# A change to a kernel

A Trainium2 kernel in raw Bass. Each change is traced through the code before it is run; then its result is given, and at the end why.

## The inputs

From the reference program:

~~~python
D_MODEL = 2048
BATCH = 1
SEQ = 256
DEPTH = 1
MEM_LEN = 256
N_BRANCH = 4
MIX_WIDTH = D_MODEL // 4
NSA_HEAD_DIM = 64
NSA_HEADS = MIX_WIDTH // NSA_HEAD_DIM
NSA_KV_GROUPS = 2
NSA_GQA = NSA_HEADS // NSA_KV_GROUPS
NSA_N_BRANCH = 3
NSA_CMP_LEN = 32
NSA_CMP_STRIDE = 16
NSA_SEL_BLOCK = 64
NSA_N_SEL = 16
NSA_WINDOW = 512
NSA_Q_BLOCK = 128
NSA_FORCE_SCORE = 1e6
HGRN_HEAD_DIM = 128
HGRN_HEADS = MIX_WIDTH // HGRN_HEAD_DIM
HGRN_CHUNK = 64
HGRN_F_MIN = 1e-6
POOL_WINDOWS = (2, 4, 8, 16)
POOL_GROUPS = 4
POOL_GROUP_DIM = MIX_WIDTH // POOL_GROUPS
SG_CHUNK = 128
SG_HEADS = 4
SG_HEAD_DIM = MIX_WIDTH // SG_HEADS
X_HEADS = 4
X_HEAD_DIM = 128
X_WIDTH = X_HEADS * X_HEAD_DIM
D_FF = 5632
CONV_WIDTH = 3
LN_EPS = 1e-5
NEG_INF = -1e30
DEEPNORM_ALPHA = (2 * DEPTH) ** 0.25
DEEPNORM_BETA = (8 * DEPTH) ** -0.25
W_IN_COLS = sum(IN_SPLITS)
N_MEM = 256
MLSTM_WIDTH = D_MODEL // 2
MLSTM_HEADS = 4
MLSTM_HEAD_DIM = MLSTM_WIDTH // MLSTM_HEADS
MLSTM_CHUNK = 64
def setup_inputs(seed=0):
    out = dict(first_inputs(seed))
    for name, value in second_inputs(seed + 1).items():
        if name != "x":
            out[name + "_2"] = value
    return out
def setup_inputs(seed=0):
    import zlib
    import numpy as np
    out = dict(_drawn_inputs(seed))
    spreads = {}
    factors = {'nsa_cmp_pos': 2.89,
     'hgrn_norm_g': 6.471,
     'pool_scale': 4.862,
     'sg_ln_g': 8.0,
     'sg_ln_b': 8.0,
     'sg_b': 5.568,
     'mem_ln_g': 8.0,
     'mem_ln_b': 7.231,
     'ffn_conv_b': 8.0,
     'conv_b_2': 8.0,
     'mh_g_2': 8.0,
     'rel_bias_2': 3.138}
    for name, (base, spread) in spreads.items():
        noise = np.random.default_rng([zlib.crc32(name.encode()), seed]).standard_normal(out[name].shape)
        drawn = base * np.exp(spread * noise) if base else spread * noise
        out[name] = jnp.asarray(drawn.astype(out[name].dtype))
    for name, factor in factors.items():
        out[name] = (out[name] * factor).astype(out[name].dtype)
    return out
~~~

## The kernel

This version passes the check below. Parts that the changes do not touch are left out, as marked.

~~~python
import itertools
from contextlib import ExitStack, contextmanager
import numpy as np
import concourse.bass as bass
from concourse import mybir
F32 = mybir.dt.float32
F32R = mybir.dt.float32r
ALU = mybir.AluOpType
ACT = mybir.ActivationFunctionType
AX = mybir.AxisListType.X
P = 128
T = 256
NT = T // P
D = 2048
DC = D // P
CB = 4
UNIT = CB * P
SLOTS = 4
NB = D // UNIT
FF = 5632
FC = FF // P
FB = FF // UNIT
ALPHA = 2.0 ** 0.25
EPS = 1e-5
NEG = -1e30
FAR = 1e35
MIX = 512
C_Q, C_KV, C_HG, C_POOL, C_SG, C_MERGE = 0, 512, 1304, 3352, 3864, 4888
C2_GATE, C2_DQ = 4096, 4104
NCMP = 15
REL = 32
SKEW = 384
STAGES = [("nsa_q", 4), ("nsa_kv", 8), ("xmem", 8), ("hgrn", 16), ("pool", 4), ("sgu", 8), ("gates", 64), ("merge", 16),
          ("mix_out", 16), ("xq", 4), ("xo", 4), ("ffn_in", 8 * FB), ("ffn_out", 4 * FB),
          ("gates2", 1), ("mlstm", 16), ("mlstm1", 16), ("dilated", 24), ("out2", 16), ("x2", 48), ("xo2", 16),
          ("ffn2_in", 8 * FB), ("ffn2_out", 4 * FB)]
BASE, _n = {}, 0
for _name, _u in STAGES:
    BASE[_name] = _n
# ... lines 40 to 45 stand in the diff
T_BLOCK = [("T", 0, UNIT, h, h * UNIT) for h in range(NT)]
KV1_COLS, GATE_COLS, SPARSE_GATES = 280, 8, 24
KV1_BLOCK = [("F", 0, P, 0, 0), ("F", P, P, 0, T), ("F", 2 * P, SPARSE_GATES, 0, 2 * T)]
def part_of(unit):
    if BASE["nsa_kv"] + CB <= unit < BASE["xmem"]:
        return slice(0, CB), slice(0, KV1_COLS)
    if unit == GATE_UNIT:
        return slice(0, 1), slice(0, DC * GATE_COLS)
    return slice(0, CB), slice(0, UNIT)
ROWS = [(0, "lb", 4), (0, "pool_scale", 4), (0, "sg_b", 4),
        (0, "cw0", FC), (0, "cw1", FC), (0, "cb2", DC),
        (1, "cw2", FC), (1, "cb", FC),
        (2, "c2w0", DC), (2, "c2w1", DC), (2, "c2w2", DC), (2, "c2w3", DC)]
ROW_TILES = 3
ROW_AT, ROW_N = {}, [0] * ROW_TILES
for _t, _name, _r in ROWS:
    ROW_AT[_name] = (_t, ROW_N[_t])
    ROW_N[_t] += _r
def shape_tables():
    p = np.arange(P)[:, None]
    u = np.arange(2 * P)[None, :]
    dist = P + p - u
    ident = np.eye(P)
    tri = (p <= np.arange(P)[None, :]) * 1.0
    ones = np.ones((P, P))
    core = np.concatenate([ident, tri, ones], 1)
# ... lines 72 to 93 left out
    at, n = {}, 0
    for k, v in parts.items():
        at[k] = (n, n + v.shape[1])
# ... lines 97 to 101 left out
    def at(self, key, k=1):
        self.n[key] = self.n.get(key, 0) + k
        return self.n[key] + self.off.get(key, 0)
# ... lines 105 to 116 left out
class Shadow:
    def __init__(self, first, end, blocks):
        self.first, self.end, self.blocks = BASE[first], BASE[end], blocks
        self.ends = list(itertools.accumulate(UNITS_OF[kind] for kind, _ in blocks))
# ... lines 121 to 131 left out
def two_blocks(nc, a, tables, out):
    tab_at, _ = shape_tables()
    ctx = ExitStack()
    with ctx:
        def place(name, at, shape, dt=F32):
# ... lines 137 to 139 left out
        def sem(name):
            return ctx.enter_context(nc.semaphore(name))
        KB = 1024
        W0 = 16512
        wraw = place("wraw", W0, [P, SLOTS, CB, UNIT])
        whi = place("whi", W0 + 32 * KB, [P, SLOTS, CB, UNIT], F32R)
        wlo = place("wlo", W0 + 64 * KB, [P, SLOTS, CB, UNIT], F32R)
# ... lines 147 to 156 left out
        res = place("res", Z0, [P, DC, T])
# ... lines 158 to 187 left out
        m_k = place("m_k", Y1 + 10 * KB, [P, 4, T])
# ... lines 189 to 239 left out
        l_tab = place("l_tab", Y1 + 18 * KB, [P, 2 * P])
        l_s = place("l_s", Y1 + 19 * KB, [P, 2, T])
        l_gate = place("l_gate", Y1 + 21 * KB, [P, NT, 8])
        l_gb = place("l_gb", Y1 + 21 * KB + 128, [P, 8])
        l_gt = place("l_gt", Y1 + 8 * KB, [GATE_COLS, T])
        l_lf = place("l_lf", Y1 + 21 * KB + 256, [P, NT, 4])
        l_cum = place("l_cum", Y1 + 21 * KB + 512, [P, NT, 4])
        l_i = place("l_i", Y1 + 21 * KB + 640, [P, NT, 4])
        l_e = place("l_e", Y1 + 21 * KB + 768, [P, NT, 4])
        l_a = place("l_a", Y1, [P, 4, T])
        l_b = place("l_b", Y1 + 4 * KB, [P, 4, T])
        l_pt = place("l_pt", Y1 + 8 * KB, [P, NT, 2 * P])
        l_h = place("l_h", Y1 + 10 * KB, [P, MIX])
        BIAS_HEADS = [(0, 4), (4, 2), (6, 2)]
        b_vec = [place(f"b_vec{n}", X0 + 16 * KB if n == 0 else Y1 + 24 * KB, [P, heads, SKEW])
                 for n, (_, heads) in enumerate(BIAS_HEADS)]
        b_hot = place("b_hot", Y1 + 22 * KB, [REL, SKEW])
        b_rel = place("b_rel", Y1 + 23 * KB + 512, [REL, 8])
        ps = ctx.enter_context(nc.psum_tensor("ps", [P, 8 * 512], F32))
        PC = 2048
        PT_ = 3072
        PO = 3584
        TURN_AT = (PT_, PC)
        FLIP_AT = (PT_, PO, PC)
        kv_dram = nc.dram_tensor("kv_dram", [2, P, 4 * T], F32)
        gate_dram = nc.dram_tensor("gate_dram", [4, NB, P, 4 * T], F32)
        kept_dram = nc.dram_tensor("kept_dram", [P, NB, NT, UNIT], F32)
        bias_dram = nc.dram_tensor("bias_dram", [8, P, SKEW], F32)
        loaded = [sem(f"loaded{j}") for j in range(SLOTS)]
        first_half = [sem(f"first_half{h}") for h in range(2)]
        first_high = sem("first_high")
        first_low = sem("first_low")
        pos_in = sem("pos_in")
        hi_done = sem("hi_done")
        lo_done = sem("lo_done")
        unit_done = sem("unit_done")
        block_saved = sem("block_saved")
        tokens_in = [sem(f"tokens_in{q}") for q in range(NB)]
        memory_in = [sem(f"memory_in{q}") for q in range(NB)]
        kv_out = sem("kv_out")
        kv_in = sem("kv_in")
        operand = sem("operand")
        core_in = sem("core_in")
        params_in = sem("params_in")
        params_turned = sem("params_turned")
        small_in = sem("small_in")
        dve_step = sem("dve_step")
        tokens_again = [sem(f"tokens_again{q}") for q in range(NB)]
        gains_in = sem("gains_in")
        normed = sem("normed")
        flipped = sem("flipped")
        high_ready = sem("high_ready")
        kept_out = sem("kept_out")
        kept_in = sem("kept_in")
        piece_ready = sem("piece_ready")
        result_ready = sem("result_ready")
        shifted = sem("shifted")
        mapped = sem("mapped")
        left_ready = sem("left_ready")
# ... lines 299 to 337 left out
        def paired(x):
            return x.rearrange("p k (j h e) -> p k j h e", j=4, h=2)
        def apart(x):
            return x.rearrange("p k (h j e) -> p k h j e", j=4, h=2)
# ... lines 342 to 346 left out
        def rows(w, r0, c0, cols=UNIT):
            return w[r0:r0 + UNIT, c0:c0 + cols].rearrange("(k p) n -> p k n", p=P)
        win, win2 = a["w_in"][0], a["w_in_2"][0]
# ... lines 350 to 365 left out
        def _(sp):
            w = Walk()
            def load(src, cols=UNIT, chunks=CB):
                g = w.at("unit")
                slot = (w.n["unit"] - 1) % SLOTS
                if w.n["unit"] > SLOTS:
                    sp.wait_ge(lo_done, g - SLOTS)
                sp.dma_start(wraw[:, slot, 0:chunks, 0:cols], src).then_inc(loaded[slot], 16)
            def column(mat, c0, cols=UNIT, k=D, r0=0):
                for u in range(k // UNIT):
                    load(rows(mat, r0 + u * UNIT, c0, cols), cols)
            def narrow_unit(src):
                g = w.at("unit")
                slot = (w.n["unit"] - 1) % SLOTS
                sp.wait_ge(lo_done, g - SLOTS)
                sp.dma_start(narrow(wraw[:, slot]), src.rearrange("(k p) n -> p k n", p=P)).then_inc(loaded[slot], 16)
            def narrow_column(mat, c0):
                for half in range(2):
                    for u in range(2):
                        narrow_unit(mat[u * 2 * UNIT:(u + 1) * 2 * UNIT, c0 + half * T:c0 + half * T + T])
            def tokens(dst, src, landed, which=range(NB)):
                for q in which:
                    sp.dma_start(dst[:, q], src.rearrange("(n p) d -> p n d", p=P)[:, :, q * UNIT:(q + 1) * UNIT]
                                 ).then_inc(landed[q], 16)
            def features(dst, src, landed, which=range(NB)):
# ... lines 391 to 402 stand in the diff
            column(win, C_KV + UNIT, KV1_COLS)
            narrow_column(a["xattn_k"][0], 0)
            column(a["xattn_v"][0], 0)
            for j in range(4):
                (narrow_column if j < 2 else column)(win, C_HG + j * MIX)
            narrow_column(win, C_POOL)
            column(win, C_SG)
            column(win, C_SG + MIX)
            for n in range(4):
                for cb in range(NB):
                    column(win, C_MERGE + n * D + cb * UNIT)
            for n in range(4):
                for cb in range(NB):
                    load(wb[n, :, cb * UNIT:(cb + 1) * UNIT].rearrange("(k p) n -> p k n", p=P))
            def square(mat):
                with sp.Fori(0, NB // 2) as i, w.loop(i, 0, NB // 2, {"unit": 8}):
                    for cb in range(2):
                        for u in range(4):
                            load(mat[u * UNIT:(u + 1) * UNIT, bass.ds(i * 2 * UNIT + cb * UNIT, UNIT)]
                                 .rearrange("(k p) n -> p k n", p=P))
            def ffn(gate, gate_c, up, up_c, down):
                with sp.Fori(0, FB) as i, w.loop(i, 0, FB, {"unit": 8}):
                    for mat, c0 in ((gate, gate_c), (up, up_c)):
                        for u in range(4):
                            load(mat[u * UNIT:(u + 1) * UNIT, bass.ds(i * UNIT + c0, UNIT)]
                                 .rearrange("(k p) n -> p k n", p=P))
                with sp.Fori(0, FB) as i, w.loop(i, 0, FB, {"unit": 4}):
                    for cb in range(NB):
                        load(down[bass.ds(i * UNIT, UNIT), cb * UNIT:(cb + 1) * UNIT]
                             .rearrange("(k p) n -> p k n", p=P))
            sp.wait_ge(unit_done, BASE["merge"])
# ... lines 434 to 439 left out
            for g in range(2):
                for c0 in (0, 1024, 2048, 3072):
                    (narrow_column if g and c0 < 2048 else column)(win2, c0 + g * UNIT)
                    if g + c0 == 0:
                        load(a["gates_2"], DC * GATE_COLS, 1)
# ... lines 445 to 447 left out
            for units in ((0, 1, 2), (3,)):
                for cb in range(2):
                    for u in units:
                        load(rows(a["w_out_2"][0], u * UNIT, cb * UNIT))
            column(a["w_out_2"][0], 2 * UNIT)
            sp.wait_ge(piece_ready, pieces("mixed2"))
            features(mem2, a["mem_2_features"], tokens_in)
# ... lines 455 to 458 left out
            with sp.Fori(1, 4) as i, w.loop(i, 1, 3, {"unit": 12}):
                for name in ("xk_2", "xv_2", "xq_2"):
                    mat = a[name][0]
                    for u in range(4):
                        if name == "xv_2":
                            load(mat[u * UNIT:(u + 1) * UNIT, bass.ds(i * UNIT, UNIT)]
                                 .rearrange("(k p) n -> p k n", p=P))
                        else:
                            r = u % 2 * 2 * UNIT
                            narrow_unit(mat[r:r + 2 * UNIT, bass.ds(i * UNIT + u // 2 * T, T)])
            for units in ((0, 1, 2), (3,)):
                for cb in range(2):
                    for u in units:
                        load(rows(a["xo_2"][0], u * UNIT, cb * UNIT))
            column(a["xo_2"][0], 2 * UNIT)
            column(a["xo_2"][0], 3 * UNIT)
            ffn(a["w1_2"][0], 0, a["w3_2"][0], 0, a["w2_2"][0])
            assert w.n["unit"] == UNITS
            for h in range(NT):
                for q in range(NB):
                    sp.wait_ge(answer_ready, NB * h + q + 1)
                    sp.dma_start(out[0, h * P:h * P + P, q * UNIT:(q + 1) * UNIT], tok[:, q, h, :]).then_inc(out_done, 16)
            sp.wait_ge(out_done, 16 * NT * NB)
        @block.scalar
        def _(act):
            w = Walk()
            def hi(n):
                for _ in range(n):
                    g = w.at("unit")
                    slot = (w.n["unit"] - 1) % SLOTS
                    act.wait_ge(loaded[slot], w.at(f"slot{slot}", 16))
                    if w.n["unit"] > SLOTS:
                        act.wait_ge(unit_done, g - SLOTS)
# ... lines 492 to 503 stand in the diff
                    slot = w.at("unit") - 1
                    act.wait_ge(loaded[slot], w.at(f"slot{slot}", 16))
                    for h in range(2):
                        x = act.activation(paired(whi[:, slot])[:, :, :, h, :], apart(wraw[:, slot])[:, :, h, :, :], ACT.Copy)
                    x.then_inc(hi_done, 1)
            def small(dst, src):
                act.dma_start(dst, src).then_inc(small_in, 16)
            def mapping(*ins):
                act.wait_ge(shifted, w.at("shifted"))
                for n, (dst, src, fn) in enumerate(ins):
                    x = act.activation(dst, src, fn)
                    if n == len(ins) - 1:
                        x.then_inc(mapped, 1)
            def save_turned(dst, src):
                act.wait_ge(turned, w.at("turned"))
                act.activation(dst, src, ACT.Copy).then_inc(turned_saved, 1)
            def gains_for(name):
                act.dma_start(gain_t[name][:, :], norm_w[name][0].partition_broadcast(P)).then_inc(gains_in, 16)
                act.dma_start(bias_t[name][:, :], norm_w[name][1].partition_broadcast(P)).then_inc(gains_in, 16)
            def high(dst, q, bank):
                act.wait_ge(flipped, w.at("flipped"))
                act.activation(dst[:, 4 * q:4 * q + 4, :], ps[:, bank:bank + 1024].rearrange("p (s t) -> p s t", s=4),
                               ACT.Copy).then_inc(high_ready, 1)
            def high_of(dst, src, q, landed):
                act.wait_ge(tokens_in[q], landed)
                c = slice(CB * q, CB * q + CB)
                act.activation(dst[:, c, :], src[:, c, :], ACT.Copy).then_inc(high_ready, 1)
# ... lines 531 to 542 left out
            def tile_high(dst, i):
# ... lines 544 to 546 left out
                act.activation(dst[:, 4 * q:4 * q + 4, h * P:h * P + P],
                               ps[:, bank:bank + UNIT].rearrange("p (s t) -> p s t", s=4), ACT.Copy).then_inc(high_ready, 1)
# ... lines 549 to 552 left out
                hi(1)
                tile_high(dst, 2)
                tile_deviation(1)
                hi(1)
                tile_high(dst, 3)
                hi(1)
                for i in range(4, 8):
                    tile_high(dst, i)
            at_unit = [behind_sparse.first]
            gates = [0]
            def fill(shadow, k):
                hi(min(at_unit[0] + SLOTS, shadow.end) - w.n["unit"])
                while shadow is behind_sparse and gates[0] < (at_unit[0] - BASE["gates"]) // CB:
                    save_gates()
                at_unit[0] = shadow.upto(at_unit[0], k)
            def save_gates():
                n = gates[0]
                if n:
                    act.wait_ge(gate_spilled, 16 * n)
                act.wait_ge(unit_done, BASE["gates"] + CB * (n + 1))
                act.activation(g_out[:, :], pair(FIRST_GATE + n), ACT.Sigmoid).then_inc(gate_done, 1)
                act.wait_ge(gate_done, n + 1)
                act.dma_start(gate_dram[n // NB, n % NB], g_out[:, :]).then_inc(gate_spilled, 16)
                gates[0] += 1
            act.dma_start(core[:, :], tab("core")).then_inc(core_in, 16)
            high_of(act_h, res, 0, 16)
# ... lines 579 to 585 stand in the diff
            deviation()
            hi(2)
            for q in range(NB):
                high(alt_h, q, side(q))
                hi(1)
            for t, name, r in ROWS:
                at = ROW_AT[name][1]
                src = a["sg_b"][0] if name == "sg_b" else prow_src[name].rearrange("(c p) -> c p", p=P)
                act.dma_start(prow[at:at + r, t, :], src).then_inc(params_in, 16)
            act.wait_ge(piece_ready, pieces("memory"))
            for g in range(2):
                act.dma_start(n_pos[64 * g:64 * g + 64], a["cmp_pos_rows"]).then_inc(pos_in, 16)
            small(n_tab[:, :], tab("nsa"))
            for g in range(2):
                small(n_w[64 * g:64 * g + 64], a["cmp_w_rows"])
            hi(5)
            mapping((n_gate[:, :, :], n_gate[:, :, :], ACT.Sigmoid))
            hi(3)
            for j, x in enumerate((m_k, m_v)):
                act.wait_ge(block_saved, 5 + j)
                act.dma_start(kv_dram[j], x[:, :, :].rearrange("p a b -> p (a b)")).then_inc(kv_out, 16)
            fill(behind_sparse, 2)
            fill(behind_sparse, 1)
            for g in range(2):
                for qt in range(NT):
                    for br in range(3):
# ... lines 612 to 671 left out
            def ffn(ahead, following):
                per = {"unit": 8, "silu": 1, **{f"slot{s}": 32 for s in range(4)}}
                def save_half(dst, bank, done):
                    act.wait_ge(unit_done, done)
                    x = ps[:, bank:bank + 2048].rearrange("p (s two t) -> p s two t", s=CB, two=2)
                    act.activation(dst[:, :, :], x[:, :, 1, :], ACT.Copy).then_inc(half_saved, 1)
# ... lines 678 to 687 left out
                with act.Fori(0, FB - 3) as i, w.loop(i, 0, FB - 3, {"unit": 4, **{f"slot{s}": 16 for s in range(4)}}):
# ... lines 689 to 708 left out
            act.activation(x_s[1][:, :, :], both[:, :, 1, :], ACT.Copy).then_inc(half_saved, 1)
# ... lines 710 to 718 left out
            def save_bias(n, bank):
# ... lines 720 to 723 left out
                act.activation(b_vec[n][:, :, :], ps[:, bank:bank + heads * 512].rearrange("p (h n) -> p h n", n=512)[:, :, 0:SKEW],
                               ACT.Copy).then_inc(bias_saved, 1)
# ... lines 726 to 743 left out
            for g in range(2):
# ... lines 745 to 749 left out
                q, k, _, o = l_in[g]
# ... lines 751 to 800 left out
            for head in range(4):
                hi(4)
                mapping((x2_s[:, :, :], x2_s[:, :, :], ACT.Exp))
                hi(3 if head < 3 else 2)
                save_turned(x2_pt[:, :], ps[:, PT_:PT_ + 512])
                if head < 3:
                    hi(5)
            act.wait_ge(piece_ready, pieces("xb"))
            gains_for("x5")
            hi(11)
            norm_apart(act_h)
            ffn(0, "y")
            for h in range(NT):
                mapping((rstd[:, h:h + 1], rstd[:, h:h + 1], ACT.Sqrt))
            assert w.n["unit"] == UNITS
        @block.tensor
        def _(pe):
            w = Walk()
            def products(parts, units, hi, lo, bank, chunk=0, fresh=True, last=True, first_of=None,
                         begin=0, turning=None):
                for u in range(begin, units):
                    if turning:
                        name, plan = turning
                        for q in plan[u]:
                            flip(name, q)
                    if first_of:
# ... lines 827 to 839 stand in the diff
                            begun.add(at // 512)
                            stop = last and u == units - 1 and k == CB - 1
                            kc = chunk + u * CB + k
                            for n, (wt, op) in enumerate(((whi, hi), (whi, lo), (wlo, hi))):
                                wk = wt[:, slot, k, c:c + width]
                                if kind == "F":
                                    x = op[:, kc, :]
                                    o = ps[0:width, bank + at:bank + at + T]
                                    ins = pe.matmul(o, wk, x, start=first and n == 0, stop=stop and n == 2,
                                                    skip_group_check=True)
                                else:
                                    x = op[:, kc, h * P:h * P + P]
                                    o = ps[:, bank + at:bank + at + width]
                                    ins = pe.matmul(o, x, wk, start=first and n == 0, stop=stop and n == 2,
                                                    skip_group_check=True)
                    ins.then_inc(unit_done, 1)
            def double(bank, units, hi, first_of=None, turning=None):
                for u in range(units):
                    if turning:
                        for q in turning[1][u]:
                            flip(turning[0], q)
                    if first_of:
                        pe.wait_ge(piece_ready, pieces(first_of, u + 1))
                    n = w.at("unit")
                    pe.wait_ge(hi_done, n)
                    slot = (w.n["unit"] - 1) % SLOTS
                    for k in range(CB):
                        for s in range(CB):
                            mm(ps[:, bank + s * UNIT:bank + s * UNIT + 2 * T], whi[:, slot, k, s * P:s * P + P],
                               hi[:, CB * u + k, :, :], u + k == 0, False)
                    pe.wait_ge(lo_done, n)
                    for k in range(CB):
                        for s in range(CB):
                            x = mm(ps[:, bank + s * UNIT:bank + s * UNIT + T], wlo[:, slot, k, s * P:s * P + P],
                                   hi[:, CB * u + k, 0, :], False, u + 1 == units and k + 1 == CB)
                    x.then_inc(unit_done, 1)
            def narrow_products(units, hi, bank, first_of=None, begin=0):
                for u in range(begin, units):
                    pe.wait_ge(lo_done, w.at("unit"))
                    slot = (w.n["unit"] - 1) % SLOTS
                    wh, wl = narrow(whi[:, slot]), narrow(wlo[:, slot])
# ... lines 881 to 889 left out
            def narrow_column(hi=act_h, first_of=None):
                for half in range(2):
                    b = w.at("block")
                    pe.wait_ge(block_saved, b - 2)
                    narrow_products(2, hi, ((w.n["block"] - 1) % 2) * 1024, first_of if half == 0 else None)
# ... lines 895 to 902 left out
            def gate_columns():
# ... lines 904 to 906 left out
                pe.wait_ge(lo_done, w.at("unit"))
                slot = (w.n["unit"] - 1) % SLOTS
                for kc in range(DC):
                    for n, (wt, op) in enumerate(((whi, act_h), (whi, act_l), (wlo, act_h))):
                        ins = mm(ps[0:GATE_COLS, bank:bank + T], wt[:, slot, 0, kc * GATE_COLS:(kc + 1) * GATE_COLS],
# ... lines 912 to 955 left out
            def tile_unit(unit, h, hi, lo, bank, chunk, first, last):
                slot = (unit - 1) % SLOTS
                for k in range(CB):
                    for n, (wt, op) in enumerate(((whi, hi), (whi, lo), (wlo, hi))):
                        x = mm(ps[:, bank + h * UNIT:bank + h * UNIT + UNIT], op[:, chunk + k, h * P:h * P + P], wt[:, slot, k, :],
# ... lines 961 to 963 left out
            def stay_warm(bank, n):
                for _ in range(n):
# ... lines 966 to 1098 left out
            def last_column(name, hi, lo):
# ... lines 1100 to 1102 left out
                for u in range(3):
                    pe.wait_ge(lo_done, first + u)
# ... lines 1105 to 1110 left out
                    tile_unit(w.at("unit"), 1, hi, lo, PC, CB * (u + 1), False, u == 2).then_inc(unit_done, 1)
# ... lines 1112 to 1115 left out
            def gate_apart(name):
                base = w.now("unit")
                both = [ps[:, s * UNIT:(s + 1) * UNIT].rearrange("p (x t) -> p x t", x=2) for s in range(CB)]
                for u in range(4):
# ... lines 1120 to 1122 left out
                    pe.wait_ge(hi_done, base + u + 1)
                    slot = (base + u) % SLOTS
                    for k in range(CB):
                        for s in range(CB):
                            mm(both[s][:, :, 0:P], whi[:, slot, k, s * P:s * P + P], act_hl[:, CB * u + k, :, 0:P],
                               u + k == 0, False)
                for u in range(4):
# ... lines 1130 to 1132 left out
                    pe.wait_ge(lo_done, w.at("unit"))
                    slot = (base + u) % SLOTS
                    for k in range(CB):
                        for s in range(CB):
                            mm(both[s][:, :, P:T], whi[:, slot, k, s * P:s * P + P], act_hl[:, CB * u + k, :, P:T], False, False)
                            x = mm(both[s][:, 0, :], wlo[:, slot, k, s * P:s * P + P], act_hl[:, CB * u + k, 0, :], False,
                                   u + k == 2 * CB - 2)
                    x.then_inc(unit_done, 1)
            def ffn(first_of, by_tiles=False):
# ... lines 1142 to 1171 left out
                for h in range(NT):
                    for cb in range(NB):
                        unit = w.now("unit") - NB + cb + 1 if h else w.at("unit")
                        pe.wait_ge(lo_done, unit)
                        slot = (unit - 1) % SLOTS
                        for k in range(CB):
                            for n, (wt, op) in enumerate(((whi, f_h[0]), (whi, f_l[0]), (wlo, f_h[0]))):
                                x = mm(ps[:, cb * 1024 + h * UNIT:cb * 1024 + h * UNIT + UNIT], op[:, k, h * P:h * P + P],
                                       wt[:, slot, k, :], False, k == CB - 1 and n == 2)
# ... lines 1181 to 1209 left out
            for h in range(NT):
                for c in range(3):
                    if h == 0:
                        pe.wait_ge(lo_done, first + c)
# ... lines 1214 to 1221 left out
                        tile_unit(w.at("unit"), h, alt_h, alt_l, at[c], 0, True, True).then_inc(unit_done, 1)
# ... lines 1223 to 1243 left out
            for g in range(2):
                q, k, v, _ = l_in[g]
# ... lines 1246 to 1338 left out
                pe.wait_ge(turned_saved, w.now("turned"))
                for c in range(4):
                    for kt in range(NT):
                        x = mm(ps[:, PC + c * T:PC + c * T + T], x_v[:, kt, c * P:c * P + P],
                               x2_pt[:, kt * T:kt * T + T], (c % 2) + kt == 0, kt == 1)
                x.then_inc(result_ready, 1)
                if head < 3:
                    column(T_BLOCK)
                    narrow_column(alt_h)
            column(T_BLOCK, units=3, first_of="xb", last=False)
            for cb in range(2):
                products(T_BLOCK, 4, act_h, act_l, (bank + cb * 1024) % 2048, begin=3, first_of="xb")
            column(T_BLOCK)
            last_column("x5", act_h, act_l)
            ffn("x5", by_tiles=True)
            assert w.n["unit"] == UNITS
        @block.vector
        def _(dve):
            w = Walk()
            told = [0]
            def lo(n):
                for _ in range(n):
                    g = w.at("rounded")
                    slot = (w.n["rounded"] - 1) % SLOTS
                    dve.wait_ge(hi_done, g)
                    k, c = part_of(w.n["rounded"] - 1)
# ... lines 1365 to 1377 stand in the diff
                    slot = w.at("rounded") - 1
                    dve.wait_ge(hi_done, slot + 1)
                    for h in range(2):
                        x = tt(paired(wlo[:, slot])[:, :, :, h, :], apart(wraw[:, slot])[:, :, h, :, :],
                               paired(whi[:, slot])[:, :, :, h, :].bitcast(F32), ALU.subtract)
                    x.then_inc(lo_done, 1)
            def lo_to(unit):
                lo(max(0, unit - w.n.get("rounded", 0)))
            def link(ins):
                ins.then_inc(dve_step, 1)
                dve.wait_ge(dve_step, w.at("step"))
            def tell(name, ins):
                told[0] += 1
                assert after(name) == told[0], name
                ins.then_inc(operand, 1)
                dve.wait_ge(operand, told[0])
            ahead = [0]
            def to_act(ins):
                ins.then_inc(shifted, 1)
                lo_to(ahead[0])
                dve.wait_ge(mapped, w.at("mapped"))
            def before(unit):
                lo_to(unit + SLOTS - 1)
                ahead[0] = unit + SLOTS
            def to_pe(ins):
# ... lines 1403 to 1408 left out
            def tt(dst, x, y, op):
                return dve.tensor_tensor(dst, x, y, op)
            def split(hi, low, src, name=None, piece=False):
                link(copy(hi, src))
                x = tt(low, src, hi.bitcast(F32), ALU.subtract)
# ... lines 1414 to 1439 left out
            def scaled_keys(keys, scale):
                for half in range(2):
                    dst = keys[:, 2 * half:2 * half + 2, :]
                    link(summed(dst, arrived(2)))
                    kept(dve.tensor_scalar(dst, dst, scale, None, ALU.mult))
                    if half == 0:
                        yield
# ... lines 1447 to 1462 left out
            def softmax(s, heads, n, gate=None, floor=False, weight=None, src=None):
# ... lines 1464 to 1468 left out
                to_act(tt(s, src, wide(m, n), ALU.subtract))
# ... lines 1470 to 1478 left out
            def low(name, hi, dst, q, bank=None):
# ... lines 1480 to 1482 left out
                tt(dst[:, c, :], four(ps[:, bank:bank + 1024]), hi[:, c, :].bitcast(F32), ALU.subtract).then_inc(piece_ready, 1)
                assert w.at("piece") == pieces(name, q + 1)
            def low_of(name, hi, dst, src, q):
                dve.wait_ge(high_ready, w.at("high"))
                c = slice(CB * q, CB * q + CB)
                tt(dst[:, c, :], src[:, c, :], hi[:, c, :].bitcast(F32), ALU.subtract).then_inc(piece_ready, 1)
# ... lines 1489 to 1506 left out
            def normal(name, t, q, signal):
                c = slice(q * UNIT, (q + 1) * UNIT)
                for h in range(NT):
                    dve.scalar_tensor_tensor(t[:, q, h, :], t[:, q, h, :], mv[:, h, 0:1], gain_t[name][:, c],
                                             ALU.subtract, ALU.mult).then_inc(dve_step, 1)
# ... lines 1512 to 1535 left out
            def tile_normal(name, h, which):
                for q in which:
                    c, x = slice(q * UNIT, (q + 1) * UNIT), tok[:, q, h, :]
                    dve.scalar_tensor_tensor(x, x, mv[:, h, 0:1], gain_t[name][:, c], ALU.subtract, ALU.mult).then_inc(dve_step, 1)
# ... lines 1540 to 1542 left out
                    dve.wait_ge(dve_step, w.now("step") - len(which) + 1 + n)
                    dve.scalar_tensor_tensor(x, x, rstd[:, h:h + 1], bias_t[name][:, c], ALU.mult, ALU.add).then_inc(normed, 1)
            def tile_low(name, hi, dst, i):
                q, h = i % NB, i // NB
                bank = FLIP_AT[i % 3]
                c, t = slice(CB * q, CB * q + CB), slice(h * P, h * P + P)
                dve.wait_ge(high_ready, w.at("high"))
                tt(dst[:, c, t], four(ps[:, bank:bank + UNIT]), hi[:, c, t].bitcast(F32), ALU.subtract).then_inc(piece_ready, 1)
                assert w.at("piece") == pieces(name, i + 1)
            def second_tile(name, unit):
                ahead[0] = 0
                tile_deviation(1)
                tile_low(name, act_h, act_l, 2)
                tile_normal(name, 1, (0, 1))
                tile_low(name, act_h, act_l, 3)
                tile_low(name, act_h, act_l, 4)
                lo_to(unit)
                lo_to(unit + 1)
                tile_low(name, act_h, act_l, 5)
                tile_normal(name, 1, (2,))
                lo_to(unit + 2)
                tile_low(name, act_h, act_l, 6)
                tile_normal(name, 1, (3,))
                lo_to(unit + 3)
                tile_low(name, act_h, act_l, 7)
            low_of("x", act_h, act_l, res, 0)
# ... lines 1569 to 1575 stand in the diff
                    kept(dve.tensor_scalar(n_q[:, :, :], four(arrived(4)), 0.125, None, ALU.mult))
                dve.wait_ge(memory_in[q], 16)
                statistics(mtok, q)
            deviation()
            dve.wait_ge(gains_in, gains_loaded("memory"))
            normal("memory", mtok, 0, normed)
            lo_to(9)
            normal("memory", mtok, 1, normed)
            lo_to(10)
            normal("memory", mtok, 2, normed)
            low("memory", alt_h, alt_l, 0)
            lo_to(11)
            normal("memory", mtok, 3, normed)
            low("memory", alt_h, alt_l, 1)
            x = arrived(4)
            link(copy(n_kv[:, 0:3, :], x[:, 0:768].rearrange("p (s t) -> p s t", s=3)))
            kept(copy(n_vt[:, 0, :], x[:, 768:1024]))
            lo_to(12)
            low("memory", alt_h, alt_l, 2)
            lo_to(13)
            low("memory", alt_h, alt_l, 3)
            lo_to(15)
            x = arrived(4)
            link(copy(n_kv[:, 3, :], x[:, 0:256]))
# ... lines 1600 to 1605 stand in the diff
                    src = n_kv[:, kv, 16 * half:16 * half + 240].rearrange("p (c l) -> p l c", l=16)
                    x = tt(n_win[:, kv, 16 * half:16 * half + 16, :], src,
# ... lines 1608 to 1614 stand in the diff
            ahead[0] = 20
            to_act(copy(n_gate[:, :, :].rearrange("p n c -> p (n c)"), ps[:, PO:PO + NT * SPARSE_GATES]))
            lo_to(22)
            kept(copy(m_v[:, :, :], two(arrived(4))))
            dve.wait_ge(params_turned, 1)
            for t in range(ROW_TILES):
                x = copy(pcol[:, t, 0:ROW_N[t]], ps[:, PC + t * P:PC + t * P + ROW_N[t]])
                tell("turn_params", x) if t == ROW_TILES - 1 else link(x)
            fill(behind_sparse, 2)
            fill(behind_sparse, 1)
            from_pe()
            for g in range(2):
                link(copy(n_kc[64 * g:64 * g + 64, 0:NCMP], ps[64 * g:64 * g + 64, PC + 512 * g:PC + 512 * g + NCMP]))
            to_pe(copy(n_vc[0:NCMP, :, :], ps[0:NCMP, PT_:PT_ + 1024].rearrange("p (g e) -> p g e", g=2)[:, :, 0:64]))
            dve.wait_ge(kv_out, 32)
            dve.wait_ge(small_in, 16 * SMALL["nsa"])
            for g in range(2):
                for qt in range(NT):
                    for br in range(3):
                        n = NCMP if br == 0 else P * (qt + 1)
                        dist = n_tab[:, 2 * P + 16 * qt:2 * P + 16 * qt + n] if br == 0 else n_tab[:, 2 * P - n:2 * P]
                        fill(behind_sparse, 3)
                        from_pe()
                        for j in range(4):
                            slope = 2.0 ** -(4 * g + j + 1)
# ... lines 1640 to 1650 left out
            to_act(tt(e, lb, lb, ALU.subtract))
            link(dve.reciprocal(st[:, 4:8], e))
            link(tt(e, e, st[:, 4:8], ALU.mult))
            link(tt(st[:, 8:12], e, e, ALU.subtract))
# ... lines 1655 to 1672 left out
            for l in range(8):
# ... lines 1674 to 1679 left out
                to_act(tt(ev[:, :, 0, :], last, pv[:, :, 0, :], ALU.subtract))
# ... lines 1681 to 1718 left out
            to_pe(tt(p_b[:, :, :], p_b[:, :, :], p_c[:, :, :], ALU.subtract))
# ... lines 1720 to 1732 left out
            for n in range(NT):
                link(dve.tensor_scalar(s_v[:, n, :], s_v[:, n, :], st[:, 40 + 2 * n:41 + 2 * n], st[:, 32 + n:33 + n],
                                       ALU.subtract, ALU.mult))
# ... lines 1736 to 1777 left out
            def ffn(conv):
                dve.sem_inc(silu_used, 1)
                w.at("used")
                per = {"unit": 8, "conv": 1, "silu": 1, "used": 1, "rounded": 8, "half": 2, "step": 9 if conv else 1}
                def whole(dst, side, bank):
                    dve.wait_ge(half_saved, w.at("half"))
# ... lines 1784 to 1819 left out
                def piece(k, parity, first):
# ... lines 1821 to 1826 left out
                    dve.tensor_tensor(f_l[parity][:, :, :], src, f_h[parity][:, :, :].bitcast(F32), ALU.subtract
# ... lines 1828 to 1835 left out
                with dve.Fori(0, 4) as i, w.loop(i, 0, 4, {"unit": 8, "hidden": 2, "step": 2, "rounded": 8}):
# ... lines 1837 to 1875 left out
            dve.wait_ge(half_saved, w.at("half"))
# ... lines 1877 to 1882 left out
            def below_top(t):
                tt(x_s[t][:, :, :], scores[t], wide(top[t], T), ALU.subtract).then_inc(shifted, 1)
# ... lines 1885 to 1934 left out
            def gates():
# ... lines 1936 to 1944 left out
                to_pe(tt(l_lf[:, :, :], l_lf[:, :, :], l_e[:, :, :], ALU.subtract))
            def sums():
                from_pe()
                link(copy(l_cum[:, :, :], ps[:, PC:PC + 8].rearrange("p (n h) -> p n h", n=2)))
                tell("gates2", tt(l_i[:, :, :], l_gate[:, :, 0:4], l_cum[:, :, :], ALU.subtract))
# ... lines 1950 to 1977 left out
            for g in range(2):
                q, k, _, o = l_in[g]
# ... lines 1980 to 1986 left out
                for qt in range(NT):
# ... lines 1988 to 1998 left out
                    to_act(tt(l_s[:, :, 0:n], l_s[:, :, 0:n], wide(m, n), ALU.subtract))
# ... lines 2000 to 2015 left out
                    for j in range(2):
                        link(dve.tensor_scalar(l_h[:, j * T:j * T + T], l_h[:, j * T:j * T + T], st[:, 40 + 2 * j:41 + 2 * j],
                                               st[:, 32 + j:33 + j], ALU.subtract, ALU.mult))
# ... lines 2019 to 2083 left out
            def keys():
                lo_to(w.now("unit") + 2 + 3)
                for _ in scaled_keys(x_k, 512 ** -0.5):
# ... lines 2087 to 2136 left out
            for h in range(NT):
# ... lines 2138 to 2149 left out
                for q in range(NB):
                    c, t = slice(q * UNIT, (q + 1) * UNIT), tok[:, q, h, :]
                    link(dve.scalar_tensor_tensor(t, t, mv[:, h, 0:1], gain_t["y"][:, c], ALU.subtract, ALU.mult))
                    dve.scalar_tensor_tensor(t, t, rstd[:, h:h + 1], bias_t["y"][:, c], ALU.mult, ALU.add).then_inc(answer_ready, 1)
            assert w.n["unit"] == UNITS
            assert w.n["rounded"] == UNITS
def kernel(**inputs):
# ... lines 2157 to 2164 left out
    _, table = shape_tables()
# ... lines 2166 to 2168 left out
    laid = {"x_features": by_feature(inputs["x"][0]),
# ... lines 2170 to 2183 left out
~~~

## The check

Each version is built for the chip and then run in the instruction-level simulator with its race detector on. The run must end, and the outputs must be finite and agree with the reference within bounds. A version can fail by a data race, a semaphore race, a deadlock, NaN or inf, wrong values, a read of memory that it has not written, or a refusal by the build. The simulator fills memory that was never written with NaN and refuses most reads of bytes that still belong to an earlier tile.

## Change 1, to the kernel above

~~~diff
--- before.py
+++ after.py
@@ -40,6 +40,7 @@
     _n += _u
 UNITS = _n
 FIRST_GATE = 16
+IN_HALVES = 2
 GATE_UNIT = BASE["gates2"] + CB
 LSTM_FILL = [(4, 3, 3, 3, 3), (4, 2, 2, 2, 2)]
 F_BLOCK = [("F", s * P, P, 0, s * T) for s in range(CB)]
@@ -391,12 +392,16 @@
                 for q in which:
                     sp.dma_start(dst[:, CB * q:CB * q + CB, :], src[:, CB * q:CB * q + CB, :]).then_inc(landed[q], 16)
             features(res, a["x_features"], tokens_in, (0,))
-            w.at("unit")
-            for h in range(2):
-                sp.dma_start(wraw[:, 0, 2 * h:2 * h + 2, :], rows(win, 0, C_Q)[:, 2 * h:2 * h + 2, :]).then_inc(first_half[h], 16)
-            for u in range(1, 4):
-                features(res, a["x_features"], tokens_in, (u,))
-                load(rows(win, u * UNIT, C_Q))
+            for u in range(4):
+                if u:
+                    features(res, a["x_features"], tokens_in, (u,))
+                if u < IN_HALVES:
+                    w.at("unit")
+                    for h in range(2):
+                        sp.dma_start(wraw[:, u, 2 * h:2 * h + 2, :], rows(win, u * UNIT, C_Q)[:, 2 * h:2 * h + 2, :]
+                                     ).then_inc(first_half[h], 16)
+                else:
+                    load(rows(win, u * UNIT, C_Q))
             for u in range(4):
                 load(rows(win, u * UNIT, C_KV))
                 tokens(mtok, a["mem"][0], memory_in, (u,))
@@ -492,12 +497,12 @@
                     k, c = part_of(w.n["unit"] - 1)
                     act.activation(whi[:, slot, k, c], wraw[:, slot, k, c], ACT.Copy).then_inc(hi_done, 1)
             def hi_first():
-                w.at("unit")
+                slot = w.at("unit") - 1
                 for half in range(2):
-                    act.wait_ge(first_half[half], 16)
+                    act.wait_ge(first_half[half], 16 * (slot + 1))
                     c = slice(2 * half, 2 * half + 2)
                     for h in range(2):
-                        x = act.activation(paired(whi[:, 0, c])[:, :, :, h, :], apart(wraw[:, 0, c])[:, :, h, :, :], ACT.Copy)
+                        x = act.activation(paired(whi[:, slot, c])[:, :, :, h, :], apart(wraw[:, slot, c])[:, :, h, :, :], ACT.Copy)
                     x.then_inc(hi_done if half else first_high, 1)
             def hi_by_pairs(n):
                 for _ in range(n):
@@ -579,7 +584,7 @@
             hi_first()
             for q in range(1, NB):
                 high_of(act_h, res, q, 16)
-                hi_by_pairs(1)
+                hi_first() if q < IN_HALVES else hi_by_pairs(1)
             act.wait_ge(piece_ready, pieces("x"))
             gains_for("memory")
             hi(5)
@@ -827,13 +832,11 @@
                         pe.wait_ge(piece_ready, pieces(first_of, u + 1))
                     n = w.at("unit")
                     slot = (w.n["unit"] - 1) % SLOTS
-                    if w.n["unit"] == 1:
-                        pe.wait_ge(first_low, 1)
-                    else:
-                        pe.wait_ge(lo_done, n)
+                    halved = w.n["unit"] <= IN_HALVES
+                    pe.wait_ge(first_low if halved else lo_done, n)
                     for k in range(CB):
-                        if w.n["unit"] == 1 and k == 2:
-                            pe.wait_ge(lo_done, n)
+                        if halved and k == 2:
+                            pe.wait_ge(lo_done, w.n["unit"])
                         begun = set()
                         for kind, c, width, h, at in parts:
                             first = fresh and u == 0 and k == 0 and at // 512 not in begun
@@ -1365,13 +1368,13 @@
                     dve.tensor_tensor(wlo[:, slot, k, c], wraw[:, slot, k, c], whi[:, slot, k, c].bitcast(F32),
                                       ALU.subtract).then_inc(lo_done, 1)
             def lo_first():
-                w.at("rounded")
+                slot = w.at("rounded") - 1
                 for half in range(2):
-                    dve.wait_ge(hi_done if half else first_high, 1)
+                    dve.wait_ge(hi_done if half else first_high, slot + 1)
                     c = slice(2 * half, 2 * half + 2)
                     for h in range(2):
-                        x = tt(paired(wlo[:, 0, c])[:, :, :, h, :], apart(wraw[:, 0, c])[:, :, h, :, :],
-                               paired(whi[:, 0, c])[:, :, :, h, :].bitcast(F32), ALU.subtract)
+                        x = tt(paired(wlo[:, slot, c])[:, :, :, h, :], apart(wraw[:, slot, c])[:, :, h, :, :],
+                               paired(whi[:, slot, c])[:, :, :, h, :].bitcast(F32), ALU.subtract)
                     x.then_inc(lo_done if half else first_low, 1)
             def lo_by_pairs(n):
                 for _ in range(n):
@@ -1569,7 +1572,7 @@
             lo_first()
             for q in range(1, NB):
                 low_of("x", act_h, act_l, res, q)
-                lo_by_pairs(1)
+                lo_first() if q < IN_HALVES else lo_by_pairs(1)
             for q in range(NB):
                 lo_to(5 + q)
                 if q == 2:
@@ -1600,6 +1603,8 @@
             link(copy(n_vt[:, 1, :], x[:, 256:512]))
             kept(copy(n_gt[:, :], x[0:SPARSE_GATES, 512:768]))
             lo_to(18)
+            key_halves = scaled_keys(m_k, 128 ** -0.5)
+            next(key_halves)
             dve.wait_ge(pos_in, 32)
             for kv in range(2):
                 for half in range(2):
@@ -1608,7 +1613,7 @@
                            n_pos[:, kv, 16 * half:16 * half + 16].unsqueeze(2).to_broadcast([P, 16, NCMP]), ALU.add)
                     to_pe(x) if kv + half == 2 else link(x)
             lo_to(19)
-            for _ in scaled_keys(m_k, 128 ** -0.5):
+            for _ in key_halves:
                 pass
             from_pe()
             link(copy(n_v[:, :, :, :].rearrange("p v n e -> p (v n e)"), ps[:, PT_:PT_ + 2 * T]))
~~~

### Trace

1. Hunks in order.
 - `IN_HALVES = 2` is a new constant.
 - sync queue: units 1 and 2 (slots 0 and 1 of `wraw`) each load as two half DMAs. They increment `first_half[0]` and `first_half[1]`. Unit 2 no longer goes through `load`, so it no longer increments `loaded[1]`.
 - `hi_first`: the slot is a variable, and the wait is `16 * (slot + 1)` on `first_half[half]`. It writes `whi[:, slot, c]` and increments `first_high` or `hi_done`.
 - scalar call site: `hi_first()` for q = 1, `hi_by_pairs(1)` for q = 2 and 3.
 - tensor `products`: `first_low` is waited for units 1 and 2, then `lo_done` at k = 2.
 - `lo_first`: the slot is a variable, on `wlo`, `first_high`, `hi_done`, `first_low` and `lo_done`.
 - vector call site: `lo_first()` for q = 1.
 - `scaled_keys(m_k, ...)`: its first half moves ahead of the compressed windows, and its second half stays after `lo_to(19)`. This touches `m_k`, `block_saved`, `dve_step` and PSUM reads.

2. Counters for slot 1. `load` increments `loaded[slot]` by 16 per call. `hi` and `hi_by_pairs` wait for `w.at(f"slot{slot}", 16)`, which counts only their own calls. Could the first later user of slot 1 wait for 32? `hi_first` calls only `w.at("unit")`, so the slot1 counter stays 0. The next slot 1 unit is 6, whose `load` brings `loaded[1]` to 16, and `hi` waits for 16. In `load`, `w.n["unit"]` is 5 for the first KV unit, because `w.at("unit")` ran twice in the halves and twice in `load`. Its wait is `lo_done >= 1`. The counts agree.

3. Shapes. `wraw[:, 1, 0:2]` is [P, 2, 512], and `apart` splits 512 as (h j e) = 2*4*64. The source `rows(win, 512, C_Q)[:, 0:2, :]` has the same shape. Unit 1 uses slot 0 and unit 2 uses slot 1, so `slot = w.at("unit") - 1` gives 0 then 1. The indices are legal.

4. Compute semaphores of the halves.
 - Scalar: unit 1 brings `first_high` to 1 and `hi_done` to 1. Unit 2 brings them to 2 and 2. Each increment comes from the one scalar queue.
 - Vector: `lo_first` for unit 2 waits for `first_high >= 2`, then `hi_done >= 2`. It brings `first_low` to 2 and `lo_done` to 2.
 - Tensor: unit 2 waits for `first_low >= 2`, reads chunks 0 and 1, and at k = 2 waits for `lo_done >= 2`.
 - Unit 3 has `halved` false and waits for `lo_done >= 3`, which `lo_by_pairs` gives. `hi_by_pairs` has slot 2, reading `loaded[2]` at 16.
 These three engines' counts hold, provided that the scalar reads see landed data.

5. The DMA semaphore of the halves. The increments are `.then_inc(first_half[h], 16)` at u = 0 and again at u = 1. Their order on the sync queue is: unit 1 half 0 (`first_half[0]`), unit 1 half 1 (`first_half[1]`), features 1, unit 2 half 0 (`first_half[0]`), unit 2 half 1 (`first_half[1]`). Does anything make the sync engine wait between the two DMAs on `first_half[0]`? Between them stand only `features(...)`, whose body is a plain `dma_start`, and `w.at("unit")`, which only counts at trace time. No `wait_ge` is there, so both DMAs on `first_half[0]` may be in flight together.

6. The wait side. For slot 0 the scalar engine executes `act.wait_ge(first_half[0], 16)`. The total to come is 32, from two DMAs of 16 each. The Trainium skill's DMA page says that each participating SDMA engine posts its own +1 when its share lands. It says that completion is not FIFO per issuing engine, and that two DMAs in flight on one semaphore let a wait pass before the first has fully landed. A concrete case: 15 engines finish their share of unit 1 half 0, and one of them also finishes its share of unit 2 half 0. The count is 16 while one engine's partitions of `wraw[:, 0, 0:2]` are still unwritten. Could sharing a ring help? One engine's own shares are ordered at its increments, but a slow engine is not held to a fast one, so the count mixes. Nothing closes this.

7. The same for the other values. `first_half[1] >= 16` is mixed in the same way. The waits for 32 need every increment of both DMAs, so unit 2 itself is safe. Before the change each `first_half` had exactly one DMA, so 16 was its full count. Other streams printed here wait for totals (`pos_in` 32, `kv_out` 32), keep one semaphore per piece (`tokens_in[q]`), or gate reuse (`load` waits on `lo_done` before reusing `loaded[slot]`; `save_gates` waits for `gate_spilled` at 16 * n). The new wait for 16 with 32 outstanding is unlike those.

8. The moved key half. Could `next(key_halves)` hang, because `arrived(2)` needs units 13 and 14 before the window operand is given to the tensor engine? By the stage sizes, `nsa_q` and `nsa_kv` take units 1 to 12, so the first key half is units 13 and 14. `lo_to(18)` comes just before it and waits for `hi_done >= 18`. The scalar `hi` for unit 18 waits for `unit_done >= 14`. So both units are finished before that point, without the window operand, and the hang is closed.

9. The order of saved blocks. The generator saves one half per step, and no other `kept` stands between `next(key_halves)` and the remaining loop. The scalar wait `block_saved >= 5` for `m_k` thus keeps its meaning: q, two KV blocks, two key halves. The second half still waits until after `lo_to(19)`. The dst slice of half 0 is `m_k` at Y1 + 10 KiB to 12 KiB.

10. Does the early `m_k` write hit `n_pos` or `n_kv`, which the windows read afterwards? Their `place` lines are left out, so this cannot be decided. `n_win` is written before the second key half and after the first, with its address also unprinted. The verdict does not rest on this.

11. Weighing. Slots, counts and key order hold as far as they are printed. The fault met first is `act.wait_ge(first_half[0], 16)`, in the opening instructions: increments of two unordered DMAs can satisfy it. A stale or unwritten read of `wraw` slot 0 would be its consequence, but the ambiguous wait itself is present on every schedule and is what a race detector should name. What could spare it is a detector that treats one queue's DMAs as completing in order. The forecast is a semaphore race on `first_half`.

Verdict before the run: it fails with a semaphore race (chance of passing: 14 in 100).

### Result

The version failed with a semaphore race.

~~~text
SemaphoreRace: Activation (I-1067) waits for semaphore $104 first_half0 >= 16, which can be met by SP (I-181) (incremented it to 16) and also by SP (I-184) (incremented it to 32): on hardware the wait may pass after either.
~~~

## Trying a fix

Step 6 found this fault: the message's Activation wait `first_half0 >= 16` can be met by SP's I-181 or I-184, unit 1's and unit 2's first halves. `first_half[1]` has the same slip. A repair needs one semaphore per half DMA; a sync wait between the units would delay their loads.

~~~diff
--- before.py
+++ after.py
@@ -268,5 +268,5 @@
         bias_dram = nc.dram_tensor("bias_dram", [8, P, SKEW], F32)
         loaded = [sem(f"loaded{j}") for j in range(SLOTS)]
-        first_half = [sem(f"first_half{h}") for h in range(2)]
+        first_half = [sem(f"first_half{h}") for h in range(2 * IN_HALVES)]
         first_high = sem("first_high")
         first_low = sem("first_low")
@@ -400,5 +400,5 @@
                     for h in range(2):
                         sp.dma_start(wraw[:, u, 2 * h:2 * h + 2, :], rows(win, u * UNIT, C_Q)[:, 2 * h:2 * h + 2, :]
-                                     ).then_inc(first_half[h], 16)
+                                     ).then_inc(first_half[2 * u + h], 16)
                 else:
                     load(rows(win, u * UNIT, C_Q))
@@ -500,5 +500,5 @@
                 slot = w.at("unit") - 1
                 for half in range(2):
-                    act.wait_ge(first_half[half], 16 * (slot + 1))
+                    act.wait_ge(first_half[2 * slot + half], 16)
                     c = slice(2 * half, 2 * half + 2)
                     for h in range(2):
~~~

With `2 * u + h` on the sync queue and `2 * slot + half` on the scalar engine, each of four semaphores gets one DMA of 16 and one wait for 16, so no other increment can meet a wait. The patch takes two more semaphores, and the total in use is not printed. The larger risk is the earlier write of `m_k`, whose neighbours' placements are left out and whose fault the first message could have hidden. A pass is likelier. Chance of passing: 82 in 100.

The patched version passed the check.

The pass confirms that the ambiguous waits are gone and that the earlier `m_k` half causes no fault the check can see; the patched version was not run on a chip. The patch cures the fault: each half DMA has its own semaphore. It keeps both halved units and the moved key half, adds no wait on the sync queue, and gives up only two further semaphores. The doubt about `m_k` rested on left-out placements. One semaphore per half DMA is not the only repair: a sync wait for the earlier half's full count, or a scalar wait for all 32 before either unit is read, would also remove the ambiguity.

## Why change 1 failed

The deciding rule comes from the Trainium skill's DMA page: participating engines each post their own +1 as their data lands, and two DMAs in flight on one semaphore can fill each other's count. An increment that a wait did not count is safe when it is ordered after the wait or after the counted increments. The later half's increments were ordered after neither. Before the change, one DMA per semaphore protected these lines.

A chip could be harmed by the failing version. The wait can pass while part of `wraw[:, 0, 0:2]` has not landed, and `hi_first` would then round unlanded bytes into `whi`. The page reports stale partitions from this pattern on trn2; this kernel was not run on one.

The trace in hindsight. The forecast before the run was right. Steps 5 and 6 decided it.

One detail in step 5 is false: "Between them stand only `features(...)`, whose body is a plain `dma_start`, and `w.at("unit")`". The DMA of unit 1 half 1 on `first_half[1]` stands there too, as that step's own list shows; the conclusion is unchanged.

Step 10 rested on left-out `place` lines. The patched version keeps the early `m_k` half and the slot-indexed halves, so its pass settles that doubt, and the counts of steps 2, 4, 8 and 9, for the simulator only. No second fault appeared. The ambiguity of `first_half[1]` in step 7 is the same fault, and the patch removes it as well.

To carry over. When a one-off DMA becomes a loop that reuses its semaphore, check that the later DMA's increments are ordered after the wait or after all the increments that the wait counts. If they are ordered after neither, a wait for a partial total such as 16 of 32 does not prove that the first transfer has landed. Then order the DMAs, wait for the full total, or give each in-flight DMA its own semaphore.
